# Two-layer transformer with stick-breaking attention, dilated attention, SwiGLU and RMSNorm

A Trainium2 kernel in Tile, and a series of changes to it. Each change is traced through the code, then its result is given.

Activations stay transposed in SBUF: `H` holds the residual stream as eight chunks of 128 features by 512 tokens, and `X` holds a high and a low float32r part of each chunk. `Weights` streams packed raws through two `raw` slots, splits each into four units of high and low parts in the `whi` and `wlo` rings, and hands them out in one fixed order, so that each product with a weight is three matmuls. Each `mixer` projects q, k and v, then runs sixteen heads in a software pipeline that computes weights for head `h` while it transposes and applies those of head `h - 1`, with projection and output pieces placed between as filler. PSUM is shared as three `z`, two `t`, two `pj` and one `av` bank. Dependences between engines come from the tracked accesses to tiles, and a tile waits for a slot of its tag at its first write.

## The reference

~~~python
import jax, jax.numpy as jnp
from jax import lax
import numpy as np
D_MODEL = 1024
BATCH = 1
SEQ = 512
DEPTH = 2
N_HEADS = 16
HEAD_DIM = D_MODEL // N_HEADS
D_FF = -(-8 * D_MODEL // (3 * 256)) * 256
N_A_LAYERS = DEPTH // 2
N_B_LAYERS = DEPTH - N_A_LAYERS
BLOCK = 128
ROPE_THETA = 10000.0
NORM_EPS = 1e-6
DILATED_BRANCHES = ((128, 1), (512, 4), (2048, 16))
kernel_name = "yoco_stickbreak_dilated_hybrid"
def _rmsnorm(h, g):
    hf = h.astype(jnp.float32)
    y = hf * lax.rsqrt(jnp.mean(hf * hf, axis=-1, keepdims=True) + NORM_EPS)
    return (y * g.astype(jnp.float32)).astype(h.dtype)
def _rope(a):
    s, d = a.shape[1], a.shape[3]
    inv_freq = ROPE_THETA ** (-jnp.arange(0, d, 2, dtype=jnp.float32) / d)
    ang = jnp.arange(s, dtype=jnp.float32)[:, None] * inv_freq[None, :]
    cos = jnp.cos(ang)[:, None, :]
    sin = jnp.sin(ang)[:, None, :]
    af = a.astype(jnp.float32)
    a1, a2 = af[..., : d // 2], af[..., d // 2:]
    return jnp.concatenate([a1 * cos - a2 * sin, a2 * cos + a1 * sin], axis=-1).astype(a.dtype)
def _swiglu(h, w_gate, w_up, w_down):
    return (jax.nn.silu(h @ w_gate) * (h @ w_up)) @ w_down
def _stick_breaking(q, k, v):
    b, s, h, d = q.shape
    nq = s // BLOCK
    scale = d ** -0.5
    kh = k.transpose(0, 2, 1, 3)
    vh = v.transpose(0, 2, 1, 3)
    qblk = q.reshape(b, nq, BLOCK, h, d).transpose(1, 0, 3, 2, 4)
    key_pos = jnp.arange(s)
    def one_block(args):
        qb, bi = args
        qpos = bi * BLOCK + jnp.arange(BLOCK)
        strict = key_pos[None, :] < qpos[:, None]
        z = jnp.einsum('bhqd,bhkd->bhqk', qb, kh).astype(jnp.float32) * scale
        log_stay = jnp.where(strict, jax.nn.log_sigmoid(-z), 0.0)
        log_after = lax.cumsum(log_stay, axis=3, reverse=True) - log_stay
        w = jnp.where(strict, jnp.exp(jax.nn.log_sigmoid(z) + log_after), 0.0)
        return jnp.einsum('bhqk,bhkd->bhqd', w, vh.astype(jnp.float32)).astype(q.dtype)
    out = lax.map(one_block, (qblk, jnp.arange(nq)))
    return out.transpose(1, 0, 3, 2, 4).reshape(b, s, h, d)
def _to_blocks(a, r):
    b, s, h, d = a.shape
    n = s // r
    nb = -(-n // BLOCK)
    a = a.reshape(b, n, r, h, d).transpose(0, 2, 3, 1, 4)
    a = jnp.pad(a, ((0, 0), (0, 0), (0, 0), (0, nb * BLOCK - n), (0, 0)))
    return a.reshape(b, r, h, nb, BLOCK, d)
def _from_blocks(a, s):
    b, r, h, nb, blk, e = a.shape
    n = s // r
    a = a.reshape(b, r, h, nb * blk, e)[:, :, :, :n]
    return a.transpose(0, 3, 1, 2, 4).reshape(b, s, h, e)
def _dilated_branch(qb, kb, vb, steps):
    nb = qb.shape[3]
    scale = qb.shape[-1] ** -0.5
    k_prev = jnp.concatenate([jnp.zeros_like(kb[:, :, :, :1]), kb[:, :, :, :-1]], axis=3)
    v_prev = jnp.concatenate([jnp.zeros_like(vb[:, :, :, :1]), vb[:, :, :, :-1]], axis=3)
    k_band = jnp.concatenate([k_prev, kb], axis=4)
    v_band = jnp.concatenate([v_prev, vb], axis=4)
    z = jnp.einsum('brhnqd,brhnkd->brhnqk', qb, k_band).astype(jnp.float32) * scale
    qi = jnp.arange(BLOCK)[:, None]
    kj = jnp.arange(2 * BLOCK)[None, :]
    dist = BLOCK + qi - kj
    key_idx = (jnp.arange(nb)[:, None, None] - 1) * BLOCK + kj[None]
    valid = (dist >= 0)[None] & (dist <= steps)[None] & (key_idx >= 0)
    z = jnp.where(valid, z, -jnp.inf)
    m = jnp.max(z, axis=-1, keepdims=True)
    p = jnp.exp(z - m)
    den = jnp.sum(p, axis=-1, keepdims=True)
    o = jnp.einsum('brhnqk,brhnkd->brhnqd', p, v_band.astype(jnp.float32)) / den
    lse = m + jnp.log(den)
    return o, lse
def _dilated_attention(q, kv_blocks):
    s = q.shape[1]
    outs, lses = [], []
    for (window, r), (kb, vb) in zip(DILATED_BRANCHES, kv_blocks):
        o, lse = _dilated_branch(_to_blocks(q, r), kb, vb, window // r)
        outs.append(_from_blocks(o, s))
        lses.append(_from_blocks(lse, s))
    wts = jax.nn.softmax(jnp.stack(lses, axis=0), axis=0)
    return jnp.sum(wts * jnp.stack(outs, axis=0), axis=0).astype(q.dtype)
def setup_inputs(seed: int = 0) -> dict:
    key = jax.random.key(seed)
    ks = jax.random.split(key, 14)
    d, f = D_MODEL, D_FF
    nrm = lambda k, shape, fan: jax.random.normal(k, shape, jnp.float32) * fan ** -0.5
    gain = lambda k, shape: 1.0 + 0.02 * jax.random.normal(k, shape, jnp.float32)
    return {
        "x": jax.random.normal(ks[0], (BATCH, SEQ, d), jnp.float32),
        "norm_mix": gain(ks[1], (DEPTH, d)),
        "w_qkv_a": nrm(ks[2], (N_A_LAYERS, d, 3 * d), d),
        "w_o_a": nrm(ks[3], (N_A_LAYERS, d, d), d),
        "norm_kv": gain(ks[4], (d,)),
        "w_kv": nrm(ks[5], (d, 2 * d), d),
        "w_q_b": nrm(ks[6], (N_B_LAYERS, d, d), d),
        "w_o_b": nrm(ks[7], (N_B_LAYERS, d, d), d),
        "norm_ffn": gain(ks[8], (DEPTH, d)),
        "w_gate": nrm(ks[9], (DEPTH, d, f), d),
        "w_up": nrm(ks[10], (DEPTH, d, f), d),
        "w_down": nrm(ks[11], (DEPTH, f, d), f),
        "norm_final": gain(ks[12], (d,)),
    }
def reference(x, norm_mix, w_qkv_a, w_o_a, norm_kv, w_kv, w_q_b, w_o_b,
              norm_ffn, w_gate, w_up, w_down, norm_final):
    b, s, d = x.shape
    h = x
    kv_blocks = None
    for layer in range(DEPTH):
        hn = _rmsnorm(h, norm_mix[layer])
        if layer < N_A_LAYERS:
            q, k, v = jnp.split(hn @ w_qkv_a[layer], 3, axis=-1)
            q = q.reshape(b, s, N_HEADS, HEAD_DIM)
            k = k.reshape(b, s, N_HEADS, HEAD_DIM)
            v = v.reshape(b, s, N_HEADS, HEAD_DIM)
            o = _stick_breaking(q, k, v).reshape(b, s, d)
            h = h + o @ w_o_a[layer]
        else:
            j = layer - N_A_LAYERS
            if layer == N_A_LAYERS:
                kv = _rmsnorm(h, norm_kv) @ w_kv
                ks_, vs_ = jnp.split(kv, 2, axis=-1)
                ks_ = _rope(ks_.reshape(b, s, N_HEADS, HEAD_DIM))
                vs_ = vs_.reshape(b, s, N_HEADS, HEAD_DIM)
                kv_blocks = tuple((_to_blocks(ks_, r), _to_blocks(vs_, r))
                                  for (_, r) in DILATED_BRANCHES)
            q = _rope((hn @ w_q_b[j]).reshape(b, s, N_HEADS, HEAD_DIM))
            o = _dilated_attention(q, kv_blocks).reshape(b, s, d)
            h = h + o @ w_o_b[j]
        h = h + _swiglu(_rmsnorm(h, norm_ffn[layer]), w_gate[layer], w_up[layer], w_down[layer])
    return _rmsnorm(h, norm_final)
_drawn_inputs = setup_inputs
def setup_inputs(seed=0):
    import zlib
    import numpy as np
    out = dict(_drawn_inputs(seed))
    spreads = {}
    factors = {'norm_mix': 3.496, 'norm_kv': 8.0, 'norm_ffn': 3.107, 'norm_final': 2.889}
    for name, (base, spread) in spreads.items():
        noise = np.random.default_rng([zlib.crc32(name.encode()), seed]).standard_normal(out[name].shape)
        drawn = base * np.exp(spread * noise) if base else spread * noise
        out[name] = __import__('jax').numpy.asarray(drawn.astype(out[name].dtype))
    for name, factor in factors.items():
        out[name] = (out[name] * factor).astype(out[name].dtype)
    return out
~~~

## The kernel

This version passes the check below.

~~~python
import numpy as np
from contextlib import ExitStack, contextmanager
import concourse.bass as bass
import concourse.tile as tile
from concourse import mybir
F = mybir.dt.float32
FR = mybir.dt.float32r
BF = mybir.dt.bfloat16
AF = mybir.ActivationFunctionType
OP = mybir.AluOpType
PSUM = bass.MemoryType.PSUM
D = 1024
S = 512
NH = 16
HD = 64
FF = 2816
NP = NH // 2
NF = FF // 128
EPS = 1e-6
PARTS = [(0, 6), (6, 12), (12, 18), (18, 22)]
NEG = -1.0e30
FILL = (3, 3)
O_ORDER = [(g, q) for g in range(3) for q in range(3)] + [(0, 3), (1, 3), (2, 3)] + [(3, q) for q in range(4)]
G_MIX0, G_MIX1, G_KV, G_FFN0, G_FFN1, G_FIN = (8 * i for i in range(6))
def ffn_order():
    seq = []
    done = 0
    for i, (a, b) in enumerate(PARTS):
        upto = min(b + 2, NF) if i + 1 < len(PARTS) else NF
        for f in range(done, upto):
            seq.append(("gu", f))
        done = upto
        seq.append(("dn", i))
    return seq
def mixer_order():
    return ([("qk", 0), ("v", 0), ("qk", 1), ("v", 1), ("qk", 2), ("qk", 3), ("v", 2), ("qk", 4), ("qk", 5),
             ("v", 3), ("qk", 6), ("qk", 7)] + [("o", g) for g in range(4)])
def raw_list():
    raws = []
    for layer in range(2):
        raws += [(kind, layer, i) for kind, i in mixer_order()]
        for kind, i in ffn_order():
            if kind == "gu":
                raws.append(("gu", layer, i))
            else:
                raws += [("dn", layer, i, n) for n in range(0, 8, 2)]
    return raws
def raw_width(r):
    if r[0] == "dn":
        a, b = PARTS[r[2]]
        return 2 * 128 * (b - a)
    return 2048
def pack_weights(w_qkv_a, w_o_a, w_kv, w_q_b, w_o_b, w_gate, w_up, w_down):
    def cols(m, n):
        k = m.shape[0] // 128
        return m[:, 128 * n:128 * n + 128].reshape(k, 128, 128).transpose(1, 0, 2).reshape(128, -1)
    def block(m, r):
        return m[:, 256 * r[2]:256 * r[2] + 256].reshape(8, 128, 256).transpose(1, 0, 2).reshape(128, -1)
    wq = [w_qkv_a[0][:, :D], w_q_b[0]]
    wk = [w_qkv_a[0][:, D:2 * D], w_kv[:, :D]]
    wv = [w_qkv_a[0][:, 2 * D:], w_kv[:, D:]]
    wo = [w_o_a[0], w_o_b[0]]
    parts = []
    for r in raw_list():
        l = r[1]
        if r[0] == "qk":
            t = [cols(wq[l], r[2]), cols(wk[l], r[2])]
        elif r[0] == "v":
            t = [block(wv[l], r)]
        elif r[0] == "o":
            b = [block(wo[l], (0, 0, g)) for g in range(4)]
            t = [b[g][:, 512 * q:512 * q + 512] for g, q in O_ORDER[4 * r[2]:4 * r[2] + 4]]
        elif r[0] == "gu":
            t = [cols(w_gate[l], r[2]), cols(w_up[l], r[2])]
        else:
            a, b = PARTS[r[2]]
            m = w_down[l][128 * a:128 * b]
            t = [cols(m, r[3]), cols(m, r[3] + 1)]
            if crossed(r):
                h = t[0].shape[1] // 2
                t = [t[0][:, :h], t[1][:, :h], t[0][:, h:], t[1][:, h:]]
        parts.append(np.concatenate(t, axis=1).reshape(-1))
    return np.concatenate(parts)
def crossed(r):
    return r[0] == "dn" and r[2] == len(PARTS) - 1 and r[3] == 0
def shape_constants():
    i = np.arange(128)
    ones = np.ones((128, 128))
    ident = np.eye(128)
    diag = np.where(i[None, :] >= i[:, None], NEG, 0.0)
    blocks = []
    for off in (256, 256, 128, 0):
        d = off + i[:, None] - i[None, :]
        c = (d <= 128).astype(np.float64) + (d % 4 == 0) + (d % 16 == 0)
        c = np.where(d >= 0, c, 0.0)
        blocks.append(np.where(c > 0, np.log(np.maximum(c, 1.0)), NEG))
    cst = np.concatenate([ones, ident] + blocks + [diag], axis=1).astype(np.float32)
    inv = np.float32(10000.0) ** (-np.arange(0, HD, 2, dtype=np.float32) / np.float32(HD))
    ang = np.arange(S, dtype=np.float32)[:, None] * inv[None, :]
    cos = np.cos(ang).astype(np.float32).T
    sin = np.sin(ang).astype(np.float32).T
    cs = np.concatenate([np.tile(cos, (4, 1)), np.tile(np.concatenate([-sin, sin]), (2, 1))], axis=1)
    return np.ascontiguousarray(cst), np.ascontiguousarray(cs)
class Weights:
    RB = 2
    AHEAD = 3
    def __init__(self, tc, pool, wflat, gains):
        self.tc, self.nc, self.pool, self.w, self.gains = tc, tc.nc, pool, wflat, gains
        self.raws = raw_list()
        self.units = []
        for i, r in enumerate(self.raws):
            n = raw_width(r)
            for j in range(4):
                gain = None
                if r[1] == 1 and r[0] == "qk":
                    gain = ("k", (G_MIX1, G_KV)[j // 2] + 4 * (j % 2))
                elif r[1] == 1 and r[0] == "v":
                    gain = ("v", G_KV + 2 * j)
                self.units.append((i, j * n // 4, n // 4, gain))
        self.offs = np.concatenate([[0], np.cumsum([128 * raw_width(r) for r in self.raws])]).tolist()
        self.rt = {}
        self.wt = {}
        self.nraw = self.nsplit = self.nget = 0
    def load(self, pieces=1):
        i = self.nraw
        if i >= len(self.raws):
            return
        n = raw_width(self.raws[i])
        t = self.pool.tile([128, 2048], F, name="raw", bufs=self.RB)
        m = n // pieces
        def dma(j):
            self.nc.sync.dma_start(t[:, m * j:m * j + m], bass.AP(
                tensor=self.w.tensor, offset=self.w.offset + self.offs[i] + m * j, ap=[[n, 128], [1, m]]))
        self.rt[i] = t
        self.nraw += 1
        if pieces > 1:
            return [lambda j=j: dma(j) for j in range(pieces)]
        dma(0)
    def split(self):
        u = self.nsplit
        nc = self.nc
        i, o, n, gain = self.units[u]
        while self.nraw <= i:
            self.load()
        v = self.rt[i][:, o:o + n]
        hi = self.pool.tile([128, 512], FR, name="whi", bufs=self.AHEAD + 1)
        lo = self.pool.tile([128, 512], FR, name="wlo", bufs=self.AHEAD + 1)
        if gain:
            m = 256 if gain[0] == "v" else 128
            for k in range(n // m):
                g = self.gains[:, gain[1] + k:gain[1] + k + 1]
                c = slice(m * k, m * k + m)
                nc.scalar.activation(hi[:, c], v[:, c], AF.Copy, scale=g)
                nc.vector.scalar_tensor_tensor(lo[:, c], v[:, c], g, hi[:, c].bitcast(F),
                                               op0=OP.mult, op1=OP.subtract)
        else:
            nc.scalar.activation(hi[:, :n], v, AF.Copy)
            nc.vector.tensor_sub(lo[:, :n], v, hi[:, :n].bitcast(F))
        self.wt[u] = (hi, lo)
        self.nsplit += 1
        if u % 4 == 3:
            self.load()
    def get(self, kind):
        u = self.nget
        while self.nsplit <= min(u + self.AHEAD, len(self.units) - 1):
            self.split()
        assert self.raws[self.units[u][0]][0] == kind, (self.raws[self.units[u][0]], kind)
        self.nget += 1
        return self.wt.pop(u)
def trunk(ctx, tc, xT, gains_d, wflat, cst_d, cs_d, outT):
    nc = tc.nc
    pe, act, dve, pool, sp = nc.tensor, nc.scalar, nc.vector, nc.gpsimd, nc.sync
    sb = ctx.enter_context(tc.tile_pool(name="sb", bufs=1))
    ps = ctx.enter_context(tc.tile_pool(name="ps", bufs=1, space=PSUM))
    A_RINGS = {"z": 5, "w": 5, "tf": 1, "tq": 2, "ah": 4, "al": 4, "hl": 1, "mov": 4, "sta": 5}
    B_RINGS = {"z": 6, "tf": 1, "rp": 4, "ah": 4, "al": 4, "hl": 2, "mov": 4, "sta": 5}
    rings = {}
    H = sb.tile([128, 8, 512], F, name="H")
    X = sb.tile([128, 8, 2, 512], FR, name="X")
    VO = sb.tile([128, 9, 1024], FR, name="VO")
    R = sb.tile([128, 512], F, name="R")
    ACC = sb.tile([128, 512], F, name="ACC")
    CS = sb.tile([128, 2, 512], F, name="CS")
    gains = sb.tile([128, 48], F, name="gains")
    cst = sb.tile([128, 6 * 128], F, name="cst")
    idb = sb.tile([128, 128], BF, name="idb")
    maskA = sb.tile([128, 128], BF, name="maskA")
    rtok = sb.tile([128, 4], F, name="rtok")
    nrm = sb.tile([128, 13], F, name="nrm")
    ones = cst[:, 0:128]
    idf = cst[:, 128:256]
    maskB = cst[:, 256:768]
    W = Weights(tc, sb, wflat, gains)
    def TS():
        return sb.tile([128, 512], F, name="s", bufs=3)
    def T(name, dt=F, k=1):
        shape = [128, 512] if k == 1 else [128, k, 512]
        return rings["pool"].tile(shape, dt, name=name, bufs=rings["n"][name])
    @contextmanager
    def phase(name, n):
        with tc.tile_pool(name=name, bufs=1, reuse_waits="tile") as p:
            rings.update(pool=p, n=n)
            yield
    nz = [0]
    def zb():
        return ps.tile([128, 512], F, name="z", bufs=3)
    def tb():
        return ps.tile([128, 512], F, name="t", bufs=2)
    def zbank():
        nz[0] += 1
        return zb() if (nz[0] - 1) % 5 < 3 else tb()
    def pjbank():
        return ps.tile([128, 512], F, name="pj", bufs=2)
    def avbank():
        return ps.tile([128, 512], F, name="av", bufs=1)
    def mm(out, a, b, start, stop):
        pe.matmul(out, a, b, start=start, stop=stop, skip_group_check=True)
    def mm3(out, wh, wl, xh, xl, start, stop):
        mm(out, wh, xh, start, False)
        mm(out, wh, xl, False, False)
        mm(out, wl, xh, False, stop)
    def copy_pool(out, in_):
        pool.tensor_scalar(out, in_, 1.0, 1.0, op0=OP.mult, op1=OP.mult)
    pool.memset(nrm[:, 12:13], 1.0)
    act.activation(nrm[:, 12:13], nrm[:, 12:13], AF.Sqrt)
    sp.dma_start(gains, gains_d)
    first = W.load(4)
    for c in range(8):
        sp.dma_start(H[:, c, :], xT[:, c, :])
        if c % 2 == 0:
            first[c // 2]()
    sp.dma_start(cst, cst_d[:, 0:768])
    W.load()
    tmp = TS()
    sp.dma_start(tmp[:, 0:128], cst_d[:, 768:896])
    dve.tensor_copy(idb, idf)
    dve.tensor_copy(maskA, tmp[:, 0:128])
    def norm_chunk(c, gain, eng):
        h = H[:, c, :]
        if gain is None:
            act.activation(X[:, c, 0, :], h, AF.Copy)
            dve.tensor_sub(X[:, c, 1, :], h, X[:, c, 0, :].bitcast(F))
        else:
            g = gains[:, gain + c:gain + c + 1]
            act.activation(X[:, c, 0, :], h, AF.Copy, scale=g)
            dve.scalar_tensor_tensor(X[:, c, 1, :], h, g, X[:, c, 0, :].bitcast(F),
                                     op0=OP.mult, op1=OP.subtract)
        square_chunk(c, eng)
    SQ = []
    def square_chunk(c, eng, alone=False):
        h = H[:, c, :]
        if alone:
            SQ.append(TS())
            act.activation(SQ[0], h, AF.Square)
        elif c == 0:
            act.activation(ACC, h, AF.Square)
        else:
            t = TS()
            act.activation(t, h, AF.Square)
            eng.tensor_add(ACC, ACC, t)
    def rstd():
        p = zbank()
        sums = [ACC] + SQ
        for i, t in enumerate(sums):
            for c in range(4):
                mm(p[:, c:c + 1], t[:, 128 * c:128 * c + 128], ones[:, 0:1], i == 0 and c == 0,
                   i == len(sums) - 1)
        y, v, a = (nrm[:, 4 * i:4 * i + 4] for i in range(3))
        dve.tensor_scalar(v, p[:, 0:4], 1.0 / D, EPS, op0=OP.mult, op1=OP.add)
        act.activation(y, v, AF.Sqrt)
        dve.reciprocal(y, y)
        dve.scalar_tensor_tensor(a, y, -0.5, y, op0=OP.mult, op1=OP.mult)
        dve.tensor_mul(v, a, v)
        dve.scalar_tensor_tensor(rtok, v, 1.5, y, op0=OP.add, op1=OP.mult)
        q = zbank()
        for c in range(4):
            pe.transpose(q[:, 128 * c:128 * c + 128], rtok[:, c:c + 1].to_broadcast([128, 128]), idf)
        act.activation(R, q, AF.Copy)
    def proj_pieces(done):
        st = {}
        def piece(j):
            if j == 0:
                st["p"] = pjbank()
            if j % 2 == 0:
                st["w"] = W.get("qk")
            wh, wl = st["w"]
            for k in (2 * j, 2 * j + 1):
                c = slice(128 * (k % 4), 128 * (k % 4) + 128)
                mm3(st["p"], wh[:, c], wl[:, c], X[:, k, 0, :], X[:, k, 1, :], k == 0, k == 7)
        return [lambda j=j: piece(j) for j in range(4)], lambda: done(st["p"])
    def split_base(t, scale):
        hl = T("hl", FR, 2)
        if scale == 1.0:
            act.activation(hl[:, 0, :], t, AF.Copy)
            dve.tensor_sub(hl[:, 1, :], t, hl[:, 0, :].bitcast(F))
        else:
            act.activation(hl[:, 0, :], t, AF.Copy, scale=scale)
            dve.scalar_tensor_tensor(hl[:, 1, :], t, scale, hl[:, 0, :].bitcast(F),
                                     op0=OP.mult, op1=OP.subtract)
        return hl
    MOV, STA = {}, {}
    def to_moving(p, hl):
        for i in range(2):
            t = T("mov", FR, 2)
            for j in range(2):
                sp.dma_start(t[64 * j:64 * j + 64].bitcast(F), hl[64 * i:64 * i + 64].bitcast(F))
            MOV[2 * p + i] = t
    def to_stationary(p, hl):
        for i in range(2):
            t = T("sta", FR)
            for j in range(2):
                sp.dma_start(t[64 * j:64 * j + 64, :].bitcast(F), hl[64 * i:64 * i + 64, j, :].bitcast(F))
            STA[2 * p + i] = t
    def scaled(p):
        t = T("tq")
        dve.tensor_mul(t, p, R)
        return t
    def rope(p):
        t0, sw, t1 = T("rp"), T("rp"), T("rp")
        act.activation(t0, p, AF.Copy)
        for g in range(4):
            sp.dma_start(sw[32 * g:32 * g + 32, :], t0[32 * (g ^ 1):32 * (g ^ 1) + 32, :])
        dve.tensor_mul(t1, p, CS[:, 0, :])
        pool.tensor_mul(sw, sw, CS[:, 1, :])
        dve.tensor_add(t1, t1, sw)
        return t1
    def position(layer, p):
        return rope(p) if layer else scaled(p)
    def sta_pieces(layer, p):
        return proj_pieces(lambda b: to_stationary(p, split_base(position(layer, b), 0.125)))
    def mov_pieces(layer, p):
        return proj_pieces(lambda b: to_moving(p, split_base(position(layer, b), 1.0)))
    def v_pieces(g, vslot, bank):
        st = {}
        def piece(j):
            if j == 0:
                st["b"] = [bank(), bank()]
            if j % 2 == 0:
                st["w"] = W.get("v")
            wh, wl = st["w"]
            w = slice(256 * (j % 2), 256 * (j % 2) + 256)
            for c in range(4):
                x = slice(128 * c, 128 * c + 128)
                out = st["b"][c // 2][:, 256 * (c % 2):256 * (c % 2) + 256]
                mm(out, X[:, j, 0, x], wh[:, w], j == 0 and c % 2 == 0, False)
                mm(out, X[:, j, 0, x], wl[:, w], False, False)
                mm(out, X[:, j, 1, x], wh[:, w], False, j == 7)
        def done():
            for b in range(2):
                t = TS()
                for c in range(2):
                    n = slice(256 * c, 256 * c + 256)
                    act.activation(t[:, n], st["b"][b][:, n], AF.Copy, scale=rtok[:, 2 * b + c:2 * b + c + 1])
                for i in range(2):
                    v = VO[:, vslot(2 * g + i), 512 * b:512 * b + 512].rearrange("p (c e d) -> p c e d", c=2, e=4)
                    src = t.rearrange("p (c i h d) -> p c i h d", c=2, i=2, h=2)[:, :, i]
                    act.activation(v[:, :, 0:4:3], src, AF.Copy)
                    dve.tensor_sub(v[:, :, 1:3], src, v[:, :, 0:4:3].bitcast(F))
        return [lambda j=j: piece(j) for j in range(8)], done
    def fold(h, bank, oslot):
        p, i = divmod(h, 2)
        m, c = (slice(0, 64), slice(64, 128)) if i == 0 else (slice(64, 128), slice(0, 64))
        t = T("tf")
        act.activation(t[m], bank[c], AF.Copy)
        dve.tensor_add(ACC[m], bank[m], t[m])
        if i == 1:
            o = VO[:, oslot(p), :]
            act.activation(o[:, 0:512], ACC, AF.Copy)
            dve.tensor_sub(o[:, 512:1024], ACC, o[:, 0:512].bitcast(F))
    UNITS = [[(3, 0, 512)], [(2, 0, 384)], [(1, 0, 256), (0, 256, 256)]]
    def scores(h, u):
        k, q = MOV[h], STA[h]
        b = zb()
        for j, (i, o, n) in enumerate(UNITS[u]):
            lhs = q[:, 128 * i:128 * i + 128]
            mm(b[:, o:o + n], lhs, k[:, 0, :n], j == 0, False)
            mm(b[:, o:o + n], lhs, k[:, 1, :n], False, True)
        return b
    def stick_breaking(h, u):
        b = scores(h, u)
        n = sum(128 * (i + 1) for i, _, _ in UNITS[u])
        for i, o, _ in UNITS[u]:
            mm(b[:, o + 128 * i:o + 128 * i + 128], idb, maskA, False, True)
        stay, w = T("z"), T("w")
        act.activation(stay[:, :n], b[:, :n], AF.Sigmoid, scale=-1.0)
        act.activation(w[:, :n], b[:, :n], AF.Sigmoid)
        res = {}
        for i, o, _ in UNITS[u]:
            e = o + 128 * (i + 1)
            back = stay[:, o:e][:, ::-1]
            dve.tensor_tensor_scan(back, back, back, 1.0, OP.mult, OP.bypass)
            dve.tensor_mul(w[:, o:e - 1], stay[:, o + 1:e], w[:, o:e - 1])
            res[i] = w[:, o:e]
        return res
    def softmax(h, u):
        b = scores(h, u)
        t = T("z")
        st = sb.tile([128, 4, 2], F, name="st", bufs=6)
        m = len(UNITS[u])
        res = {}
        for j, (i, o, _) in enumerate(UNITS[u]):
            n = 128 * (i + 1)
            res[i] = t[:, o:o + n]
            dve.tensor_tensor_reduce(res[i], b[:, o:o + n], maskB[:, 512 - n:512], scale=1.0,
                                     scalar=-3.0e38, op0=OP.add, op1=OP.max, accum_out=st[:, 0, j:j + 1])
        dve.tensor_scalar(st[:, 1, :m], st[:, 0, :m], -1.0, None, op0=OP.mult)
        for j, (i, _, _) in enumerate(UNITS[u]):
            act.activation(res[i], res[i], AF.Exp, bias=st[:, 1, j:j + 1], accum_out=st[:, 2, j:j + 1])
        dve.reciprocal(st[:, 3, :m], st[:, 2, :m])
        for j, (i, _, _) in enumerate(UNITS[u]):
            act.activation(res[i], res[i], AF.Copy, scale=st[:, 3, j:j + 1])
        return res
    TBLOCKS = [[(3, 3, 128), (2, 2, 256), (3, 2, 384)], [(i, 1, 128 * (i - 1)) for i in (1, 2, 3)],
               [(i, 0, 128 * i) for i in range(4)]]
    TCOLS = [(128, 512), (0, 384), (0, 512)]
    def transposed(pr, u):
        b = tb()
        for i, c, o in TBLOCKS[u]:
            pe.transpose(b[:, o:o + 128], pr[i][:, 128 * c:128 * c + 128], idf)
        s, e = TCOLS[u]
        hi, lo = T("ah", FR), T("al", FR)
        if u == 0:
            pool.memset(hi[:, 0:128].bitcast(F), 0.0)
            pool.memset(lo[:, 0:128].bitcast(F), 0.0)
        act.activation(hi[:, s:e], b[:, s:e], AF.Copy)
        dve.tensor_sub(lo[:, s:e], b[:, s:e], hi[:, s:e].bitcast(F))
        return hi, lo
    AVBLOCKS = [[(2, 256, 256), (3, 0, 256)], [(1, 0, 384)], [(0, 0, 512)]]
    def av(h, w, bank, u, vslot, oslot):
        v = VO[:, vslot(h // 2), :]
        for j, (c, o, n) in enumerate(AVBLOCKS[u]):
            lhs = v[:, 256 * c + 128 * (h % 2):256 * c + 128 * (h % 2) + 128]
            for part in range(2):
                mm(bank[:, 512 - n:512], lhs, w[u][part][:, o:o + n], u == 0 and j == 0 and part == 0,
                   u == 2 and part == 1)
        if u == 2:
            fold(h, bank, oslot)
    def attention(layer, filler, vslot, oslot, then):
        weights = softmax if layer else stick_breaking
        P = {}
        for h in range(NH + 1):
            w = {}
            if h < NH:
                P[h] = weights(h, 0)
            filler(h - 1)
            if h:
                w[0] = transposed(P[h - 1], 0)
            if h < NH:
                P[h].update(weights(h, 1))
            filler(h - 1)
            if h:
                w[1] = transposed(P[h - 1], 1)
                w[2] = transposed(P[h - 1], 2)
            if h < NH:
                P[h].update(weights(h, 2))
            if h == NH - 1:
                then()
            filler(h)
            if h:
                bank = avbank()
                av(h - 1, w, bank, 0, vslot, oslot)
                av(h - 1, w, bank, 1, vslot, oslot)
            filler(h)
            if h:
                av(h - 1, w, bank, 2, vslot, oslot)
    def residual(n, p):
        dve.tensor_add(H[:, n, :], H[:, n, :], p)
    def mixer(layer, slot0, gain_next):
        vslot = lambda p: (slot0 + p) % 9
        oslot = lambda p: (slot0 + 8 + p) % 9
        with phase(f"at{layer}", B_RINGS if layer else A_RINGS):
            def whole(fs_done):
                for f in fs_done[0]:
                    f()
                return fs_done[1]
            ends = [whole(sta_pieces(layer, 0)), whole(mov_pieces(layer, 0))]
            rstd()
            if layer == 1:
                dve.tensor_mul(CS[:, 0, :], CS[:, 0, :], R)
                pool.tensor_mul(CS[:, 1, :], CS[:, 1, :], R)
            for f in ends:
                f()
            whole(v_pieces(0, vslot, zbank))()
            whole(sta_pieces(layer, 1))()
            n_mov, n_sta = rings["n"]["mov"], rings["n"]["sta"]
            fill = []
            def later(pieces_done, after):
                pieces, done = pieces_done
                fill.extend((-1, f) for f in pieces[:-1])
                fill.append((after, lambda a=pieces[-1], b=done: (a(), b())))
            for kind, i in mixer_order()[2:]:
                if kind == "qk":
                    if i > 1:
                        later(sta_pieces(layer, i), 2 * i + 1 - n_sta)
                    later(mov_pieces(layer, i), 2 * i + 1 - n_mov)
                elif kind == "v":
                    later(v_pieces(i, vslot, pjbank), -1)
            ob = {}
            def o_piece(g, kp, n, bank=None):
                if n == 0:
                    ob[g, "w"] = W.get("o")
                    if kp == 0:
                        ob[g] = [bank(), bank()]
                wh, wl = ob[g, "w"]
                for kk in range(2):
                    k = 2 * kp + kk
                    c = slice(256 * kk + 128 * n, 256 * kk + 128 * n + 128)
                    o = VO[:, oslot(k), :]
                    mm3(ob[g][n], wh[:, c], wl[:, c], o[:, 0:512], o[:, 512:1024], k == 0, k == 7)
                if kp == 3:
                    residual(2 * g + n, ob[g][n])
                    norm_chunk(2 * g + n, gain_next, dve)
            for kp in range(3):
                for n in range(2):
                    fill.append((4 * kp + 5, lambda kp=kp, n=n: o_piece(0, kp, n, pjbank)))
            def filler(z):
                for _ in range(FILL[layer]):
                    if fill and fill[0][0] <= z:
                        fill.pop(0)[1]()
            def then():
                while fill:
                    fill.pop(0)[1]()
                for kp in range(3):
                    for n in range(2):
                        o_piece(1, kp, n, zb)
            attention(layer, filler, vslot, oslot, then)
            for g, kp in O_ORDER[6:]:
                for n in range(2):
                    o_piece(g, kp, n, tb if g == 2 else pjbank)
    def ffn(layer, slot0, done):
        gs = {}
        cnt = [slot0]
        def gu(f):
            banks = []
            for j in range(2):
                p = zbank()
                for k in range(8):
                    if k % 4 == 0:
                        wh, wl = W.get("gu")
                    c = slice(128 * (k % 4), 128 * (k % 4) + 128)
                    mm3(p, wh[:, c], wl[:, c], X[:, k, 0, :], X[:, k, 1, :], k == 0, k == 7)
                banks.append(p)
            if f == 0:
                rstd()
            pg, pu = banks
            t = TS()
            dve.tensor_mul(t, pg, R)
            act.activation(t, t, AF.Silu)
            if f == NF - 1:
                act.activation(nrm[:, 12:13], t[:, 0:1], AF.Sqrt, bias=1.0, scale=0.0)
            pool.tensor_mul(t, t, R)
            dve.tensor_mul(t, t, pu)
            slot = cnt[0] % 9
            cnt[0] += 1
            g = VO[:, slot, :]
            act.activation(g[:, 0:512], t, AF.Copy)
            dve.tensor_sub(g[:, 512:1024], t, g[:, 0:512].bitcast(F))
            gs[f] = g
        def down(i):
            a, b = PARTS[i]
            m = b - a
            last = i == len(PARTS) - 1
            st = {}
            def half(n, j):
                wh, wl = W.get("dn")
                if j == 0:
                    st[n] = pjbank()
                for k in range(j * m // 2, j * m // 2 + m // 2):
                    c = slice(128 * (k - j * m // 2), 128 * (k - j * m // 2) + 128)
                    g = gs[a + k]
                    mm3(st[n], wh[:, c], wl[:, c], g[:, 0:512], g[:, 512:1024], k == 0, k == m - 1)
            order = [(n, j) for n in range(8) for j in range(2)]
            if last:
                order[:4] = [(0, 0), (1, 0), (0, 1), (1, 1)]
            for n, j in order:
                half(n, j)
                if j == 1:
                    residual(n, st[n])
                    if last:
                        done(n)
        for kind, i in ffn_order():
            (gu if kind == "gu" else down)(i)
    for c in range(8):
        norm_chunk(c, G_MIX0, dve)
    sp.dma_start(CS, cs_d.rearrange("p (a n) -> p a n", a=2))
    mixer(0, 0, G_FFN0)
    ffn(0, 0, lambda n: norm_chunk(n, None, dve))
    mixer(1, 4, G_FFN1)
    def last(n):
        square_chunk(n, dve, n == 7)
        act.activation(H[:, n, :], H[:, n, :], AF.Copy, scale=gains[:, G_FIN + n:G_FIN + n + 1])
    ffn(1, 4, last)
    rstd()
    for n in range(8):
        (pool if n in (1, 4) else dve).tensor_mul(H[:, n, :], H[:, n, :], R)
        sp.dma_start(outT[:, n, :], H[:, n, :])
def kernel(x, norm_mix, w_qkv_a, w_o_a, norm_kv, w_kv, w_q_b, w_o_b,
           norm_ffn, w_gate, w_up, w_down, norm_final):
    import concourse.bacc as _bacc
    from concourse.bass_utils import run_bass_kernel_spmd as _run
    a = [np.asarray(v) for v in (x, norm_mix, w_qkv_a, w_o_a, norm_kv, w_kv, w_q_b, w_o_b,
                                 norm_ffn, w_gate, w_up, w_down, norm_final)]
    (x, norm_mix, w_qkv_a, w_o_a, norm_kv, w_kv, w_q_b, w_o_b,
     norm_ffn, w_gate, w_up, w_down, norm_final) = a
    cst, cs = shape_constants()
    col = lambda g: g.reshape(8, 128).T
    arrays = {
        "xT": np.ascontiguousarray(x.reshape(S, 8, 128).transpose(2, 1, 0)),
        "gains": np.ascontiguousarray(np.concatenate(
            [col(norm_mix[0]), col(norm_mix[1]), col(norm_kv), col(norm_ffn[0]), col(norm_ffn[1]),
             col(norm_final)], axis=1)),
        "wflat": pack_weights(w_qkv_a, w_o_a, w_kv, w_q_b, w_o_b, w_gate, w_up, w_down),
        "cst": cst,
        "cs": cs,
    }
    nc = _bacc.Bacc("TRN2", target_bir_lowering=False, num_devices=1)
    ins = [nc.dram_tensor(k, v.shape, F, kind="ExternalInput").ap() for k, v in arrays.items()]
    out = nc.dram_tensor("outT", (128, 8, S), F, kind="ExternalOutput").ap()
    with tile.TileContext(nc) as tc, ExitStack() as ctx:
        trunk(ctx, tc, *ins, out)
    r = _run(nc, [arrays], core_ids=[0])
    o = np.asarray(r.results[0]["outT"])
    return np.ascontiguousarray(o.transpose(2, 1, 0).reshape(1, S, D))
~~~

## The check

Each version is built for the chip and then run in the instruction-level simulator with its race detector on. The run must end, and the outputs must be finite and agree with the reference within bounds. A version can fail by a data race (a PSUM bank conflict among them), a semaphore race, a deadlock, NaN or inf, wrong values, a read of memory that it has not written, or a refusal by the build. The simulator fills memory that was never written with NaN and refuses most reads of bytes that still belong to an earlier tile. Tile gives a tile its slot at its first write; tiles of one tag take their slots in the order in which the code first writes them, while other ready work may be reordered; a deadlock over slots is found when the kernel is built.

## Change 1, to the kernel above

~~~diff
--- before.py
+++ after.py
@@ -20,6 +20,7 @@
 PARTS = [(0, 6), (6, 12), (12, 18), (18, 22)]
 NEG = -1.0e30
 FILL = (3, 3)
+FIRST = (0, 1, 3, 4)
 O_ORDER = [(g, q) for g in range(3) for q in range(3)] + [(0, 3), (1, 3), (2, 3)] + [(3, q) for q in range(4)]
 G_MIX0, G_MIX1, G_KV, G_FFN0, G_FFN1, G_FIN = (8 * i for i in range(6))
 def ffn_order():
@@ -64,7 +65,7 @@
     for r in raw_list():
         l = r[1]
         if r[0] == "qk":
-            t = [cols(wq[l], r[2]), cols(wk[l], r[2])]
+            t = cross(r, [cols(wq[l], r[2]), cols(wk[l], r[2])])
         elif r[0] == "v":
             t = [block(wv[l], r)]
         elif r[0] == "o":
@@ -75,14 +76,14 @@
         else:
             a, b = PARTS[r[2]]
             m = w_down[l][128 * a:128 * b]
-            t = [cols(m, r[3]), cols(m, r[3] + 1)]
-            if crossed(r):
-                h = t[0].shape[1] // 2
-                t = [t[0][:, :h], t[1][:, :h], t[0][:, h:], t[1][:, h:]]
+            t = cross(r, [cols(m, r[3]), cols(m, r[3] + 1)])
         parts.append(np.concatenate(t, axis=1).reshape(-1))
     return np.concatenate(parts)
 def crossed(r):
-    return r[0] == "dn" and r[2] == len(PARTS) - 1 and r[3] == 0
+    return r[0] == "qk" and r[2] == 0 or r[0] == "dn" and r[2] == len(PARTS) - 1 and r[3] == 0
+def cross(r, t):
+    h = t[0].shape[1] // 2
+    return [t[0][:, :h], t[1][:, :h], t[0][:, h:], t[1][:, h:]] if crossed(r) else t
 def shape_constants():
     i = np.arange(128)
     ones = np.ones((128, 128))
@@ -113,7 +114,8 @@
             for j in range(4):
                 gain = None
                 if r[1] == 1 and r[0] == "qk":
-                    gain = ("k", (G_MIX1, G_KV)[j // 2] + 4 * (j % 2))
+                    which, part = (j % 2, j // 2) if crossed(r) else (j // 2, j % 2)
+                    gain = ("k", (G_MIX1, G_KV)[which] + 4 * part)
                 elif r[1] == 1 and r[0] == "v":
                     gain = ("v", G_KV + 2 * j)
                 self.units.append((i, j * n // 4, n // 4, gain))
@@ -167,7 +169,7 @@
         assert self.raws[self.units[u][0]][0] == kind, (self.raws[self.units[u][0]], kind)
         self.nget += 1
         return self.wt.pop(u)
-def trunk(ctx, tc, xT, gains_d, wflat, cst_d, cs_d, outT):
+def trunk(ctx, tc, xg, wflat, cst_d, cs_d, outT):
     nc = tc.nc
     pe, act, dve, pool, sp = nc.tensor, nc.scalar, nc.vector, nc.gpsimd, nc.sync
     sb = ctx.enter_context(tc.tile_pool(name="sb", bufs=1))
@@ -175,13 +177,14 @@
     A_RINGS = {"z": 5, "w": 5, "tf": 1, "tq": 2, "ah": 4, "al": 4, "hl": 1, "mov": 4, "sta": 5}
     B_RINGS = {"z": 6, "tf": 1, "rp": 4, "ah": 4, "al": 4, "hl": 2, "mov": 4, "sta": 5}
     rings = {}
-    H = sb.tile([128, 8, 512], F, name="H")
+    HG = sb.tile([128, 48 + 8 * 512], F, name="H")
+    gains = HG[:, 0:48]
+    H = HG[:, 48:].rearrange("p (c n) -> p c n", c=8)
     X = sb.tile([128, 8, 2, 512], FR, name="X")
     VO = sb.tile([128, 9, 1024], FR, name="VO")
     R = sb.tile([128, 512], F, name="R")
     ACC = sb.tile([128, 512], F, name="ACC")
     CS = sb.tile([128, 2, 512], F, name="CS")
-    gains = sb.tile([128, 48], F, name="gains")
     cst = sb.tile([128, 6 * 128], F, name="cst")
     idb = sb.tile([128, 128], BF, name="idb")
     maskA = sb.tile([128, 128], BF, name="maskA")
@@ -223,12 +226,12 @@
         pool.tensor_scalar(out, in_, 1.0, 1.0, op0=OP.mult, op1=OP.mult)
     pool.memset(nrm[:, 12:13], 1.0)
     act.activation(nrm[:, 12:13], nrm[:, 12:13], AF.Sqrt)
-    sp.dma_start(gains, gains_d)
     first = W.load(4)
     for c in range(8):
-        sp.dma_start(H[:, c, :], xT[:, c, :])
-        if c % 2 == 0:
-            first[c // 2]()
+        e = slice(48 + 512 * c if c else 0, 48 + 512 * c + 512)
+        sp.dma_start(HG[:, e], xg[:, e])
+        if c in FIRST:
+            first[FIRST.index(c)]()
     sp.dma_start(cst, cst_d[:, 0:768])
     W.load()
     tmp = TS()
@@ -364,6 +367,16 @@
         act.activation(t[m], bank[c], AF.Copy)
         dve.tensor_add(ACC[m], bank[m], t[m])
         if i == 1:
+            if p in DEN:
+                den = DEN.pop(p)
+                dve.reciprocal(den, den)
+                b = tb()
+                wide = TS()
+                copy_pool(wide.rearrange("p (c i d) -> p c i d", c=4, i=2),
+                          den.unsqueeze(3).to_broadcast([128, 4, 2, 64]))
+                for c in range(4):
+                    pe.transpose(b[:, 128 * c:128 * c + 128], wide[:, 128 * c:128 * c + 128], idf)
+                dve.tensor_mul(ACC, ACC, b)
             o = VO[:, oslot(p), :]
             act.activation(o[:, 0:512], ACC, AF.Copy)
             dve.tensor_sub(o[:, 512:1024], ACC, o[:, 0:512].bitcast(F))
@@ -392,6 +405,7 @@
             dve.tensor_mul(w[:, o:e - 1], stay[:, o + 1:e], w[:, o:e - 1])
             res[i] = w[:, o:e]
         return res
+    DEN = {}
     def softmax(h, u):
         b = scores(h, u)
         t = T("z")
@@ -473,7 +487,15 @@
                 for f in fs_done[0]:
                     f()
                 return fs_done[1]
-            ends = [whole(sta_pieces(layer, 0)), whole(mov_pieces(layer, 0))]
+            both = [pjbank(), pjbank()]
+            for k in range(8):
+                if k % 4 == 0:
+                    ws = [W.get("qk"), W.get("qk")]
+                c = slice(128 * (k % 4), 128 * (k % 4) + 128)
+                for p, (wh, wl) in zip(both, ws):
+                    mm3(p, wh[:, c], wl[:, c], X[:, k, 0, :], X[:, k, 1, :], k == 0, k == 7)
+            ends = [lambda: to_stationary(0, split_base(position(layer, both[0]), 0.125)),
+                    lambda: to_moving(0, split_base(position(layer, both[1]), 1.0))]
             rstd()
             if layer == 1:
                 dve.tensor_mul(CS[:, 0, :], CS[:, 0, :], R)
@@ -605,10 +627,9 @@
     cst, cs = shape_constants()
     col = lambda g: g.reshape(8, 128).T
     arrays = {
-        "xT": np.ascontiguousarray(x.reshape(S, 8, 128).transpose(2, 1, 0)),
-        "gains": np.ascontiguousarray(np.concatenate(
+        "xg": np.ascontiguousarray(np.concatenate(
             [col(norm_mix[0]), col(norm_mix[1]), col(norm_kv), col(norm_ffn[0]), col(norm_ffn[1]),
-             col(norm_final)], axis=1)),
+             col(norm_final), x.reshape(S, 8, 128).transpose(2, 1, 0).reshape(128, -1)], axis=1)),
         "wflat": pack_weights(w_qkv_a, w_o_a, w_kv, w_q_b, w_o_b, w_gate, w_up, w_down),
         "cst": cst,
         "cs": cs,
~~~

This change packs the gains and `xT` into one input loaded into `HG`, crosses the first `qk` raw, accumulates both first projections in one loop, and adds a `DEN` branch to `fold`. Two things are to be checked: whether the `whi` and `wlo` rings allow two `W.get("qk")` calls before either result is read, and whether packed order, gain columns and that loop agree on each unit.

`AHEAD = 3` gives `whi` and `wlo` four slots each. Counting the units of the raw from 0, the first `W.get("qk")` leaves units 0 to 3 split, and the second splits unit 4, whose first write needs a slot. The matmuls for `k` 0 to 3 read only units 0 and 1, which are already written, and wait for nothing in unit 4. They finish and free two slots. At `k == 4` units 2 and 3 are read in the same way, so no circle forms. `both` takes the two `pj` slots.

`cross` packs `wq` rows 0 to 511, `wk` rows 0 to 511, then the two second halves. `zip(both, ws)` gives units 0 and 2 to `both[0]`, and 1 and 3 to `both[1]`, each beside its own `X` chunks. `which, part` yields `G_MIX1`, `G_KV`, `G_MIX1 + 4`, `G_KV + 4`, in that order.

The eight slices `e` cover all 4144 columns of `HG`, and `FIRST` names four chunks for four pieces. Nothing inserts into `DEN`, so the new branch never runs.

Verdict: it passes the check.

Result: the version passed the check.

## Change 2, to the kernel above

This one passes the check and is taken as given; some later changes start from it.

~~~diff
--- before.py
+++ after.py
@@ -136,6 +136,18 @@
         if pieces > 1:
             return [lambda j=j: dma(j) for j in range(pieces)]
         dma(0)
+    def prep(self):
+        u = self.nprep
+        if u >= len(self.units):
+            return
+        i, o, n, gain = self.units[u]
+        if i not in self.rt:
+            return
+        if gain and gain[0] == "k":
+            v = self.rt[i][:, o:o + n].rearrange("p (k c) -> p k c", c=128)
+            g = self.gains[:, gain[1]:gain[1] + 4]
+            pass
+        self.nprep += 1
     def split(self):
         u = self.nsplit
         nc = self.nc
~~~

## Change 3, on top of change 2

~~~diff
--- before.py
+++ after.py
@@ -120,7 +120,7 @@
         self.offs = np.concatenate([[0], np.cumsum([128 * raw_width(r) for r in self.raws])]).tolist()
         self.rt = {}
         self.wt = {}
-        self.nraw = self.nsplit = self.nget = 0
+        self.nraw = self.nprep = self.nsplit = self.nget = 0
     def load(self, pieces=1):
         i = self.nraw
         if i >= len(self.raws):
@@ -146,7 +146,7 @@
         if gain and gain[0] == "k":
             v = self.rt[i][:, o:o + n].rearrange("p (k c) -> p k c", c=128)
             g = self.gains[:, gain[1]:gain[1] + 4]
-            pass
+            self.nc.gpsimd.tensor_mul(v, v, g[:, :, None].to_broadcast([128, 4, 128]))
         self.nprep += 1
     def split(self):
         u = self.nsplit
@@ -154,14 +154,15 @@
         i, o, n, gain = self.units[u]
         while self.nraw <= i:
             self.load()
+        while self.nprep <= u:
+            self.prep()
         v = self.rt[i][:, o:o + n]
         hi = self.pool.tile([128, 512], FR, name="whi", bufs=self.AHEAD + 1)
         lo = self.pool.tile([128, 512], FR, name="wlo", bufs=self.AHEAD + 1)
-        if gain:
-            m = 256 if gain[0] == "v" else 128
-            for k in range(n // m):
+        if gain and gain[0] == "v":
+            for k in range(2):
                 g = self.gains[:, gain[1] + k:gain[1] + k + 1]
-                c = slice(m * k, m * k + m)
+                c = slice(256 * k, 256 * k + 256)
                 nc.scalar.activation(hi[:, c], v[:, c], AF.Copy, scale=g)
                 nc.vector.scalar_tensor_tensor(lo[:, c], v[:, c], g, hi[:, c].bitcast(F),
                                                op0=OP.mult, op1=OP.subtract)
@@ -172,6 +173,8 @@
         self.nsplit += 1
         if u % 4 == 3:
             self.load()
+        self.prep()
+        self.prep()
     def get(self, kind):
         u = self.nget
         while self.nsplit <= min(u + self.AHEAD, len(self.units) - 1):
@@ -420,7 +423,7 @@
             act.activation(res[i], res[i], AF.Exp, bias=st[:, 1, j:j + 1], accum_out=st[:, 2, j:j + 1])
         dve.reciprocal(st[:, 3, :m], st[:, 2, :m])
         for j, (i, _, _) in enumerate(UNITS[u]):
-            act.activation(res[i], res[i], AF.Copy, scale=st[:, 3, j:j + 1])
+            pool.tensor_scalar(res[i], res[i], st[:, 3, j:j + 1], 1.0, op0=OP.mult, op1=OP.mult)
         return res
     TBLOCKS = [[(3, 3, 128), (2, 2, 256), (3, 2, 384)], [(i, 1, 128 * (i - 1)) for i in (1, 2, 3)],
                [(i, 0, 128 * i) for i in range(4)]]
@@ -534,11 +537,11 @@
                     fill.pop(0)[1]()
                 for kp in range(3):
                     for n in range(2):
-                        o_piece(1, kp, n, zb)
+                        o_piece(1, kp, n, zbank)
             attention(layer, filler, vslot, oslot, then)
             for g, kp in O_ORDER[6:]:
                 for n in range(2):
-                    o_piece(g, kp, n, tb if g == 2 else pjbank)
+                    o_piece(g, kp, n, zbank if g == 2 else pjbank)
     def ffn(layer, slot0, done):
         gs = {}
         cnt = [slot0]
~~~

This change scales gained `qk` raws in place through `prep`, moves the softmax normalisation to `pool`, and draws the banks of `o_piece` groups 1 and 2 from `zbank`. Two things are to be checked: whether each `qk` unit is multiplied exactly once before `split` reads it, and whether the `z` and `t` slots that those groups hold leave the remaining `transposed` and `o_piece` calls able to proceed.

`prep` adds one to `self.nprep` per unit, and `split` runs `while self.nprep <= u` before it reads `v`. Each gained `qk` unit is therefore multiplied once, ahead of `hi` and `lo`.

`zbank` serves remainders 0 to 2 of its call count, modulo 5, from `z` and 3 and 4 from `t`. Layer 0's mixer makes eight calls: two in `rstd`, two for `v`, two for group 1 and two for group 2. The `ffn` makes 44 and its `rstd` two. Layer 1 then uses calls 54 to 57 for `rstd` and `v`, so group 1 gets calls 58 and 59, with remainders 3 and 4. Both its banks are `t`, which has two slots.

`then()` writes them at `h == 15`, and they stay held until `residual` at `kp == 3`. `o_piece(1, 3, n)` needs `oslot(7)`, which `fold` writes after head 15. That head's `av` needs `transposed(P[15], 0)`, whose `tb()` needs a `t` slot. The circle is closed. Behind it `whi` fills with (0, 3), (1, 3), (2, 3) and (3, 0), while group 0 keeps both `pj` banks.

Verdict: it deadlocks.

Result: the version deadlocked.

~~~text
DeadlockException: Deadlock detected!
Tile t_8245 (needed by I-8246, InstMatmult from kernel.py::434) is waiting for a slot of tag 't' (without tag= or offset=, a tile's tag is its name) of pool 'ps' (bufs=2); all of that tag's slots are held by t_8185, t_8186.
Tile whi_8364 (needed by I-8366, InstActivation from kernel.py::170) is waiting for a slot of tag 'whi' (without tag= or offset=, a tile's tag is its name) of pool 'sb' (bufs=4); all of that tag's slots are held by whi_8286, whi_8304, whi_8320, whi_8338.
Tile raw_8424 (needed by I-8425, InstDMACopy from kernel.py::132) is waiting for a slot of tag 'raw' (without tag= or offset=, a tile's tag is its name) of pool 'sb' (bufs=2); all of that tag's slots are held by raw_8203, raw_8324.
[cut]
~~~

## Change 4, to the kernel above

~~~diff
--- before.py
+++ after.py
@@ -82,7 +82,10 @@
         parts.append(np.concatenate(t, axis=1).reshape(-1))
     return np.concatenate(parts)
 def crossed(r):
-    return r[0] == "dn" and r[2] == len(PARTS) - 1 and r[3] == 0
+    return r[0] == "qk" and r[2] == 0 or r[0] == "dn" and r[2] == len(PARTS) - 1 and r[3] == 0
+def cross(r, t):
+    h = t[0].shape[1] // 2
+    return [t[0][:, :h], t[1][:, :h], t[0][:, h:], t[1][:, h:]] if crossed(r) else t
 def shape_constants():
     i = np.arange(128)
     ones = np.ones((128, 128))
@@ -113,7 +116,8 @@
             for j in range(4):
                 gain = None
                 if r[1] == 1 and r[0] == "qk":
-                    gain = ("k", (G_MIX1, G_KV)[j // 2] + 4 * (j % 2))
+                    which, part = (j % 2, j // 2) if crossed(r) else (j // 2, j % 2)
+                    gain = ("k", (G_MIX1, G_KV)[which] + 4 * part)
                 elif r[1] == 1 and r[0] == "v":
                     gain = ("v", G_KV + 2 * j)
                 self.units.append((i, j * n // 4, n // 4, gain))
~~~

This change makes `crossed` true for the first `qk` raw, adds a helper `cross`, and reorders that raw's gain columns in `Weights`. Two things are to be checked: whether the gain given to each quarter of that raw belongs to the weights `pack_weights` puts there, and whether `sta_pieces` and `mov_pieces` take its units in the order in which they are packed.

In `pack_weights` the `qk` branch still reads `t = [cols(wq[l], r[2]), cols(wk[l], r[2])]`, and no line calls `cross`. The four quarters of the first `qk` raw are `wq` chunks 0 to 3, `wq` chunks 4 to 7, `wk` chunks 0 to 3 and `wk` chunks 4 to 7. In layer 1 `crossed(r)` is now true for that raw, so `which, part = (j % 2, j // 2)`. Quarter 1 gets `G_KV`, columns 16 to 19, although its weights need columns 12 to 15. Quarter 2 gets `G_MIX1 + 4`, columns 12 to 15, although it needs 16 to 19. Quarters 0 and 3 are right.

`sta_pieces` calls `W.get("qk")` at `j` 0 and 2 and so takes quarters 0 and 1 as q. `mov_pieces` takes quarters 2 and 3 as k. That is the packed order, so this place holds.

The factors are near 3.5 for `norm_mix` and 8 for `norm_kv`. Half of the terms summed into q are thus enlarged and half of those summed into k reduced, for heads 0 and 1 of layer 1. Their scores are wrong, and `w_o_b` spreads the error to every feature.

Verdict: it gives wrong values.

Result: the version gave wrong values.

~~~text
output 0 (1, 512, 1024): relative error 3.072e-01 (under 2e-2 is asked for); farthest at (0, 127, 336): -5.906301498413086 for -0.426501601934433
~~~

## Change 5, on top of change 2

~~~diff
--- before.py
+++ after.py
@@ -120,7 +120,7 @@
         self.offs = np.concatenate([[0], np.cumsum([128 * raw_width(r) for r in self.raws])]).tolist()
         self.rt = {}
         self.wt = {}
-        self.nraw = self.nsplit = self.nget = 0
+        self.nraw = self.nprep = self.nsplit = self.nget = 0
     def load(self, pieces=1):
         i = self.nraw
         if i >= len(self.raws):
@@ -146,7 +146,7 @@
         if gain and gain[0] == "k":
             v = self.rt[i][:, o:o + n].rearrange("p (k c) -> p k c", c=128)
             g = self.gains[:, gain[1]:gain[1] + 4]
-            pass
+            self.nc.gpsimd.tensor_mul(v, v, g[:, :, None].to_broadcast([128, 4, 128]))
         self.nprep += 1
     def split(self):
         u = self.nsplit
@@ -154,14 +154,15 @@
         i, o, n, gain = self.units[u]
         while self.nraw <= i:
             self.load()
+        while self.nprep <= u:
+            self.prep()
         v = self.rt[i][:, o:o + n]
         hi = self.pool.tile([128, 512], FR, name="whi", bufs=self.AHEAD + 1)
         lo = self.pool.tile([128, 512], FR, name="wlo", bufs=self.AHEAD + 1)
-        if gain:
-            m = 256 if gain[0] == "v" else 128
-            for k in range(n // m):
+        if gain and gain[0] == "v":
+            for k in range(2):
                 g = self.gains[:, gain[1] + k:gain[1] + k + 1]
-                c = slice(m * k, m * k + m)
+                c = slice(256 * k, 256 * k + 256)
                 nc.scalar.activation(hi[:, c], v[:, c], AF.Copy, scale=g)
                 nc.vector.scalar_tensor_tensor(lo[:, c], v[:, c], g, hi[:, c].bitcast(F),
                                                op0=OP.mult, op1=OP.subtract)
@@ -172,6 +173,8 @@
         self.nsplit += 1
         if u % 4 == 3:
             self.load()
+        self.prep()
+        self.prep()
     def get(self, kind):
         u = self.nget
         while self.nsplit <= min(u + self.AHEAD, len(self.units) - 1):
@@ -420,7 +423,7 @@
             act.activation(res[i], res[i], AF.Exp, bias=st[:, 1, j:j + 1], accum_out=st[:, 2, j:j + 1])
         dve.reciprocal(st[:, 3, :m], st[:, 2, :m])
         for j, (i, _, _) in enumerate(UNITS[u]):
-            act.activation(res[i], res[i], AF.Copy, scale=st[:, 3, j:j + 1])
+            pool.tensor_scalar(res[i], res[i], st[:, 3, j:j + 1], 1.0, op0=OP.mult, op1=OP.mult)
         return res
     TBLOCKS = [[(3, 3, 128), (2, 2, 256), (3, 2, 384)], [(i, 1, 128 * (i - 1)) for i in (1, 2, 3)],
                [(i, 0, 128 * i) for i in range(4)]]
~~~

This change has `prep` multiply gained `qk` raws in place on `pool` ahead of `split`, and moves the final softmax scaling from `act` to `pool`. Two things are to be checked: whether each `qk` unit of layer 1 receives its gain exactly once before `split` forms `whi` and `wlo`, and whether `transposed` reads each `res[i]` only after `pool` has scaled it.

`__init__` sets `self.nprep` to 0, and `prep` raises it by one for each unit it handles; nothing lowers it. `split` loads until `self.nraw > i`, so `self.rt` holds the raw and `while self.nprep <= u` can end. Unit `u` has then passed `prep` exactly once, before the code forms `hi` and `lo`. The two later `prep` calls handle higher units of raws already in `self.rt`. The view of four chunks of 128 columns meets gain columns `gain[1]` to `gain[1] + 3`, one each. `qk` units then take the plain copy, and `v` units keep their gain in two slices of 256. The tracked accesses to the `raw` tile put the DMA, the `pool` write and the reads in that order.

Each `res[i]` is a slice of the SBUF tile `t`. Exp writes it, `dve.reciprocal` forms `st[:, 3, :m]`, and `pool.tensor_scalar` multiplies in place by that column and by 1.0. `transposed` reads `pr[i]` in the next pass over `h`, so its `pe.transpose` is a tracked read after the `pool` write and waits for it.

Verdict: it passes the check.

Result: the version passed the check.

## Change 6, on top of change 1

~~~diff
--- before.py
+++ after.py
@@ -409,7 +409,10 @@
     def softmax(h, u):
         b = scores(h, u)
         t = T("z")
-        st = sb.tile([128, 4, 2], F, name="st", bufs=6)
+        if h % 2 == 0 and u == 0:
+            DEN[h // 2] = sb.tile([128, 4, 2], F, name="den", bufs=3)
+        den = DEN[h // 2]
+        st = sb.tile([128, 2, 2], F, name="st", bufs=6)
         m = len(UNITS[u])
         res = {}
         for j, (i, o, _) in enumerate(UNITS[u]):
@@ -419,10 +422,8 @@
                                      scalar=-3.0e38, op0=OP.add, op1=OP.max, accum_out=st[:, 0, j:j + 1])
         dve.tensor_scalar(st[:, 1, :m], st[:, 0, :m], -1.0, None, op0=OP.mult)
         for j, (i, _, _) in enumerate(UNITS[u]):
-            act.activation(res[i], res[i], AF.Exp, bias=st[:, 1, j:j + 1], accum_out=st[:, 2, j:j + 1])
-        dve.reciprocal(st[:, 3, :m], st[:, 2, :m])
-        for j, (i, _, _) in enumerate(UNITS[u]):
-            act.activation(res[i], res[i], AF.Copy, scale=st[:, 3, j:j + 1])
+            act.activation(res[i], res[i], AF.Exp, bias=st[:, 1, j:j + 1],
+                           accum_out=den[:, i, h % 2:h % 2 + 1])
         return res
     TBLOCKS = [[(3, 3, 128), (2, 2, 256), (3, 2, 384)], [(i, 1, 128 * (i - 1)) for i in (1, 2, 3)],
                [(i, 0, 128 * i) for i in range(4)]]
~~~

This change leaves the softmax weights unnormalised, collects their sums in a `den` tile per head pair, and lets `fold` divide `ACC` by them. Two things are to be checked: whether every element of `den` is written before `fold` takes its reciprocal and its slot is reused, and whether the transposed sums in `b` line up with the heads and queries of `ACC`.

A `den` tile has eight columns, four query blocks by two heads. It is created at `h % 2 == 0 and u == 0`. Over `u` 0, 1 and 2 `UNITS` names blocks 3, 2, and 1 with 0, so two heads write all eight columns through `accum_out`. The last write comes from `softmax(2p + 1, 2)` in pass `2p + 1`. `fold` pops the pair in pass `2p + 2`, later in the code and on the same tile, so the reciprocal waits for every sum. By then only the next pair's tile has been created as well, which makes two live tiles against `bufs=3`.

`wide` holds at query `q` and column `128c + 64i + d` the reciprocal for block `c` and head `i`. Transposing its four blocks puts that value at row `64i + d`, column `128c + q` of `b`. `fold` writes the even head to `ACC` rows 0 to 63 and the odd head to rows 64 to 127. `TBLOCKS` with `AVBLOCKS` put query block `c` at column `128c`, so rows and columns agree. `DEN` is empty in layer 0, where the branch is skipped.

Verdict: it passes the check.

Result: the version passed the check.

## Change 7, on top of change 5

~~~diff
--- before.py
+++ after.py
@@ -159,10 +159,11 @@
         v = self.rt[i][:, o:o + n]
         hi = self.pool.tile([128, 512], FR, name="whi", bufs=self.AHEAD + 1)
         lo = self.pool.tile([128, 512], FR, name="wlo", bufs=self.AHEAD + 1)
-        if gain and gain[0] == "v":
-            for k in range(2):
+        if gain:
+            m = 256 if gain[0] == "v" else 128
+            for k in range(n // m):
                 g = self.gains[:, gain[1] + k:gain[1] + k + 1]
-                c = slice(256 * k, 256 * k + 256)
+                c = slice(m * k, m * k + m)
                 nc.scalar.activation(hi[:, c], v[:, c], AF.Copy, scale=g)
                 nc.vector.scalar_tensor_tensor(lo[:, c], v[:, c], g, hi[:, c].bitcast(F),
                                                op0=OP.mult, op1=OP.subtract)
~~~

This change makes `split` apply the gain to every gained unit, in slices of 128 columns for `qk` and 256 for `v`, while `prep` stays in place. Two things are to be checked: whether each `qk` weight of layer 1 carries its gain exactly once after `prep` and `split` together, and whether `whi` and `wlo` are formed from the same contents of `raw`.

`split` first runs `while self.nprep <= u`, so `prep` has already executed `tensor_mul(v, v, ...)` on the unit. The quarter of `raw` then holds each weight times its gain from columns `gain[1]` to `gain[1] + 3`. The new branch is taken for every gained unit, with `m = 128` and four slices for `qk`. It reads the same `v` and applies `scale=g` for `hi` and `op0=OP.mult` with `g` for `lo`, where `g` is that same column. The pair therefore represents the weight times the gain squared. Only `qk` units suffer, because `prep` multiplies under `gain[0] == "k"` and leaves `v` units alone.

Both statements read one slice after the `pool` write and with one `g`, so `hi` and `lo` belong to one value. That place holds, but the value is wrong.

In layer 1 the surplus factor is near 3.5 on q from `norm_mix` and near 8 on k from `norm_kv`. The scores of all sixteen heads grow by a factor of about 28 before the maximum is taken, and the softmax falls almost wholly on the largest score.

Verdict: it gives wrong values.

Result: the version gave wrong values.

~~~text
output 0 (1, 512, 1024): relative error 2.070e-01 (under 2e-2 is asked for); farthest at (0, 164, 777): -0.34412166476249695 for 4.642121315002441
~~~

## Change 8, to the kernel above

~~~diff
--- before.py
+++ after.py
@@ -526,7 +526,7 @@
             attention(layer, filler, vslot, oslot, then)
             for g, kp in O_ORDER[6:]:
                 for n in range(2):
-                    o_piece(g, kp, n, tb if g == 2 else pjbank)
+                    o_piece(g, kp, n, zbank if g == 2 else pjbank)
     def ffn(layer, slot0, done):
         gs = {}
         cnt = [slot0]
~~~

This change draws the two `o_piece` banks of group 2 from `zbank` instead of `tb`. Two things are to be checked: whether the slots that the `nz` counter selects are free while group 1 still holds two `z` banks, and whether the `whi` and `wlo` rings can advance to the piece that finishes group 1 if a group 2 matmul is waiting for a bank.

In layer 0 `rstd` and the first `v` group make `zbank` calls 0 to 3, so group 2 gets call 4 from `t` and call 5 from `z`. Group 1 holds two of three `z` slots, and the last `scores` of head 15 come before `then()`, so the third comes free. The transposes of head 15 give back their `t` slots. The `ffn` makes calls 6 to 51 and layer 1 opens with 52 to 55. Group 2 there gets 56 and 57, remainders 1 and 2, both `z`. `ob[2][0]` takes the third slot, and `ob[2][1]` waits for group 1.

While it waits, the units (2, 0), (2, 1) and (2, 2) stay in three of four `whi` slots for their `n == 1` matmuls. The fourth holds (0, 3). Its matmuls write the `pj` banks of group 0 and need the folded pairs 6 and 7, so they are ready after `fold` and may pass the waiting ones. Their slot then takes (1, 3), the next in order. `o_piece(1, 3, 0)` completes, `residual` reads `ob[1][0]`, and that `z` slot goes to `ob[2][1]`. `wlo` advances alike.

Verdict: it passes the check.

Result: the version passed the check.

## Change 9, on top of change 6

~~~diff
--- before.py
+++ after.py
@@ -65,7 +65,7 @@
     for r in raw_list():
         l = r[1]
         if r[0] == "qk":
-            t = cross(r, [cols(wq[l], r[2]), cols(wk[l], r[2])])
+            t = [cols(wq[l], r[2]), cols(wk[l], r[2])]
         elif r[0] == "v":
             t = [block(wv[l], r)]
         elif r[0] == "o":
@@ -76,7 +76,10 @@
         else:
             a, b = PARTS[r[2]]
             m = w_down[l][128 * a:128 * b]
-            t = cross(r, [cols(m, r[3]), cols(m, r[3] + 1)])
+            t = [cols(m, r[3]), cols(m, r[3] + 1)]
+            if crossed(r):
+                h = t[0].shape[1] // 2
+                t = [t[0][:, :h], t[1][:, :h], t[0][:, h:], t[1][:, h:]]
         parts.append(np.concatenate(t, axis=1).reshape(-1))
     return np.concatenate(parts)
 def crossed(r):
~~~

This change makes `pack_weights` lay out `qk` raws without `cross` and writes the crossing of `dn` raws inline. Two things are to be checked: whether the first `qk` raw is packed in the order in which the loop over `both` takes its units, and whether the gain columns chosen under `crossed` match the weights in each quarter of that raw.

The first `qk` raw is now packed as `[cols(wq[l], r[2]), cols(wk[l], r[2])]`, so its four units are `wq` chunks 0 to 3, `wq` chunks 4 to 7, `wk` chunks 0 to 3 and `wk` chunks 4 to 7. The loop takes units 0 and 1 at `k == 0` and units 2 and 3 at `k == 4`. `both[0]` adds `wq` chunks 0 to 3 and then `wk` chunks 0 to 3, the latter against `X` chunks 4 to 7. `both[1]` sets `wq` chunks 4 to 7 against `X` chunks 0 to 3 and then adds `wk` chunks 4 to 7. Neither sum is q or k, so heads 0 and 1 are wrong in both layers.

The gains hold a second fault. `crossed` is true for this raw, so in layer 1 quarter 1, which is `wq`, gets `G_KV`, and quarter 2, which is `wk`, gets `G_MIX1 + 4`. Layer 0 has no `qk` gain, so the packing does its damage first.

The inline crossing of `dn` raws performs the same slicing as `cross`, so those raws are unchanged.

Verdict: it gives wrong values.

Result: the version gave wrong values.

~~~text
output 0 (1, 512, 1024): relative error 9.530e-01 (under 2e-2 is asked for); farthest at (0, 319, 787): -11.083301544189453 for 3.3517379760742188
~~~

## Change 10, to the kernel above

~~~diff
--- before.py
+++ after.py
@@ -145,11 +145,10 @@
         v = self.rt[i][:, o:o + n]
         hi = self.pool.tile([128, 512], FR, name="whi", bufs=self.AHEAD + 1)
         lo = self.pool.tile([128, 512], FR, name="wlo", bufs=self.AHEAD + 1)
-        if gain:
-            m = 256 if gain[0] == "v" else 128
-            for k in range(n // m):
+        if gain and gain[0] == "v":
+            for k in range(2):
                 g = self.gains[:, gain[1] + k:gain[1] + k + 1]
-                c = slice(m * k, m * k + m)
+                c = slice(256 * k, 256 * k + 256)
                 nc.scalar.activation(hi[:, c], v[:, c], AF.Copy, scale=g)
                 nc.vector.scalar_tensor_tensor(lo[:, c], v[:, c], g, hi[:, c].bitcast(F),
                                                op0=OP.mult, op1=OP.subtract)
~~~

This change limits the gained branch of `split` to `v` units, with a fixed loop of two slices, and sends gained `qk` units through the plain copy. Two things are to be checked: whether the `G_MIX1` and `G_KV` gains reach the `qk` product of layer 1, and whether two slices of 256 columns cover every `v` unit with its own gain column.

`ffn(0, 0, lambda n: norm_chunk(n, None, dve))` fills `X` for layer 1 with a plain split of `H`, without a gain. The gains of that mixer exist only in the unit tuples: `("k", ...)` with `G_MIX1` or `G_KV`, and `("v", ...)`. In `split` a `qk` unit now fails `gain[0] == "v"` and takes `act.activation(hi[:, :n], v, AF.Copy)` and `tensor_sub`, so `hi` and `lo` hold the raw weight. Later lines multiply q and k by `R` and `CS`, and q by 0.125, and none of these carries `norm_mix[1]` or `norm_kv`.

A `v` unit has 512 columns, two chunks of 256. Its slices 0 to 255 and 256 to 511 take columns `G_KV + 2 * j` and the next, so values keep their gain and that place holds.

The missing factors are near 3.5 for q and 8 for k. Every score of layer 1 is about 28 times too small when `maskB` is added, so the softmax of all sixteen heads is far too flat, and the attention output is wrong.

Verdict: it gives wrong values.

Result: the version gave wrong values.

~~~text
output 0 (1, 512, 1024): relative error 8.000e-01 (under 2e-2 is asked for); farthest at (0, 458, 716): 7.74501895904541 for -3.5206520557403564
~~~
